# A change to a kernel

A Trainium2 kernel in Tile. Each change is traced through the code before it is run; then its result is given, and at the end why.

## The inputs

From the reference program:

~~~python
D_MODEL = 1024
BATCH = 1
SEQ = 256
DEPTH = 2
N_EVEN = (DEPTH + 1) // 2
N_ODD = DEPTH // 2
A_QK_DIM = 64
A_V_DIM = 2 * A_QK_DIM
A_WIDTH = D_MODEL // 2
A_HEADS = A_WIDTH // A_V_DIM
ROPE_DIM = A_QK_DIM // 4
ROPE_THETA = 500000.0
Q_BLOCK = 128
B_WIDTH = D_MODEL // 2
B_HEADS = 8
B_HEAD_DIM = B_WIDTH // B_HEADS
CONV_WIDTH = 4
LRU_C = 8.0
IN_WIDTH = 3 * A_WIDTH + 2 * B_WIDTH
POOL_WINDOWS = (2, 4, 8, 16)
POOL_GROUPS = len(POOL_WINDOWS)
POOL_GROUP_DIM = D_MODEL // POOL_GROUPS
FFN_DIM = 2816
N_EXPERTS = 8
TOP_K = 2
EXPERT_DIM = 3584
NORM_EPS = 1e-6
SUBLN_EPS = 1e-5
kernel_name = "hybrid_diffattn_rglru_pool_moe"
~~~

The reference program's inputs, by name, type and shape:

~~~text
x: float32 [1, 256, 1024]
ln_mix_even: float32 [1, 1024]
w_in_even: float32 [1, 1024, 2560]
lam_q1: float32 [1, 64]
lam_k1: float32 [1, 64]
lam_q2: float32 [1, 64]
lam_k2: float32 [1, 64]
subln_g: float32 [1, 128]
conv_w: float32 [1, 4, 512]
conv_b: float32 [1, 512]
rg_wa: float32 [1, 8, 64, 64]
rg_ba: float32 [1, 8, 64]
rg_wx: float32 [1, 8, 64, 64]
rg_bx: float32 [1, 8, 64]
rg_lam: float32 [1, 512]
w_out_even: float32 [1, 1024, 1024]
ln_ffn_even: float32 [1, 1024]
ffn_wg: float32 [1, 1024, 2816]
ffn_wu: float32 [1, 1024, 2816]
ffn_wd: float32 [1, 2816, 1024]
ln_mix_odd: float32 [1, 1024]
pool_w: float32 [1, 4, 256, 256]
pool_scale: float32 [1, 1024]
ln_ffn_odd: float32 [1, 1024]
router_w: float32 [1, 1024, 8]
moe_wg: float32 [1, 8, 1024, 3584]
moe_wu: float32 [1, 8, 1024, 3584]
moe_wd: float32 [1, 8, 3584, 1024]
final_g: float32 [1024]
~~~

## The kernel

This version passes the check below. Parts that the changes do not touch are left out, as marked.

~~~python
import math
from contextlib import ExitStack
import numpy as np
import concourse.bass as bass
import concourse.tile as tile
from concourse import mybir
from concourse._compat import with_exitstack
F32 = mybir.dt.float32
F32R = mybir.dt.float32r
BF16 = mybir.dt.bfloat16
I32 = mybir.dt.int32
AF = mybir.ActivationFunctionType
OP = mybir.AluOpType
AX = mybir.AxisListType
P = 128
S = 256
D = 1024
KD = D // P
NT = S // P
W = 2048
# ... lines 21 to 23 left out
E = 8
ED = 3584
C0, C1 = 64, 32
CAP = C0 + C1
EP = ED // 512
WINDOWS = (2, 4, 8, 16)
NEG = -1.0e30
RA, RB, HB = 5, 5, 5
# ... lines 32 to 36 left out
C_MASK, C_TRI, C_ONE, C_IOTA, C_ROPE, C_BAND = 0, 128, 256, 384, 512, 576
NB = 3 * 4 * P
C_END = C_BAND + NB
Q_LNE, Q_LNF, Q_LNO, Q_LNR, Q_SUB, Q_CW, Q_CB, Q_BA, Q_BX, Q_LAM = 0, 8, 16, 24, 32, 33, 49, 53, 57, 61
Q_ID = 65
# ... lines 42 to 45 left out
def hybrid_kernel(ctx, tc, x, cst, prm, row, gate, rtr, w_in, w_out, w_gu, w_dn, w_pool, m_gu, m_dn, out):
# ... lines 47 to 49 left out
    keep = ctx.enter_context(tc.tile_pool(name="keep", bufs=1))
    raws = ctx.enter_context(tc.tile_pool(name="raws", bufs=RA))
    halves = ctx.enter_context(tc.tile_pool(name="halves", bufs=HB))
    ps_ctx = ExitStack()
    ps = ps_ctx.enter_context(tc.tile_pool(name="ps", bufs=1, space=bass.MemoryType.PSUM))
    def bank(tag, name):
        return ps.tile([P, 512], F32, tag=tag, name=name, bufs={"acc": 4, "gu": 3, "tp": 1}[tag])
    h = keep.tile([P, NT, D], F32, name="h")
    cs = keep.tile([P, C_BAND], F32, name="cs")
# ... lines 59 to 61 left out
    ident = pr[:, Q_ID:Q_ID + P]
# ... lines 63 to 66 left out
    act.activation(warm, warm, AF.Copy)
    def keep_warm(n, src):
        b = bank("gu", "warm")
        for _ in range(n):
            pe.matmul(b[:, 0:src.shape[-1]], src[:, 0:P], src, start=True, stop=True)
# ... lines 72 to 74 left out
    for c in range(FC + 1):
        if c < FC:
            order += [("gu", w_gu[2 * c]), ("gu", w_gu[2 * c + 1])]
# ... lines 78 to 80 left out
    N = E * EP
    for n in range(N + 1):
        if n < N:
# ... lines 84 to 87 left out
    raw, split, at = {}, {}, {"load": 0, "piece": 0}
    slots = [(raws, None)] * RA
    class Two:
        def __init__(self):
            self.t = [halves.tile([P, W // 2], F32, tag=t_, name="two" + t_) for t_ in ("hi", "lo")]
        def tile(self, *a, **k):
            return self.t
# ... lines 95 to 97 left out
        def tile(self, *a, **k):
            return self.t
    def more_slots(new):
        slots[:0] = [(s_, None) for s_ in new]
    def load_to(n):
        while at["load"] < min(n, len(order)):
            i = at["load"]
            r = slots.pop(0)[0]
            if hasattr(r, "tile"):
                slots.append((r, i))
                r = r.tile([P, W], F32, tag="raw", name=f"raw{i}")
            cut = 2 if i < 2 or isinstance(r, list) else 4 if i == len(order) - 1 else 1
            for a in range(cut):
                if i == 0 and a:
                    sp.dma_start(h[:, :, 512:1024], x.rearrange("(t p) d -> p t d", p=P)[:, :, 512:1024])
                s_ = slice(a * W // cut, (a + 1) * W // cut)
                sp.dma_start(r[a] if isinstance(r, list) else r[:, s_], order[i][1][:, s_])
            raw[i] = r
            at["load"] += 1
    def load_free():
        while slots[0][1] is None or slots[0][1] in used or (slots[0][1], 1) in split:
# ... lines 119 to 123 left out
    def split_half(i, a, eng=None):
        if i >= MOE0 or (i, a) in split:
            return
        s_ = slice(a * W // 2, (a + 1) * W // 2)
        r = raw[i][:, s_]
        hi, lo = split[i, a] = [halves.tile([P, W // 2], F32R, tag=tag, name=f"{tag}{i}{a}") for tag in ("hi", "lo")]
        eng = eng or (pool if on_pool(i, a) else dve)
        act.activation(hi, r, AF.Copy)
        eng.tensor_tensor(lo, r, hi.bitcast(F32), op=OP.subtract)
    def blocks(i, width):
        n = W // 2 // width
        return lambda b: [lambda u=u: split[i, b // n][u][:, b % n * width:(b % n + 1) * width] for u in range(2)]
    def run_parts(parts, splits, jobs, eng):
        for q, mms in enumerate(parts):
# ... lines 138 to 143 left out
            for dst, l, r, start, stop in mms:
                l, r = (v_() if callable(v_) else v_ for v_ in (l, r))
                pe.matmul(dst, l, r, start=start, stop=stop)
    def run_piece(products, jobs=None, when=(0, 2), eng=None, parts=4):
# ... lines 148 to 151 left out
        n = len(mms) // parts
        load_free()
        lead = 2 * i + 4
        run_parts([mms[q * n:(q + 1) * n] for q in range(parts)], {q: [divmod(lead + a, 2)] for a, q in enumerate(when)},
# ... lines 156 to 164 left out
    def halve(dh, dl, src, scale=None):
        if scale is None:
            act.activation(dh, src, AF.Copy)
            dve.tensor_sub(dl, src, dh.bitcast(F32))
        else:
            act.activation(dh, src, AF.Copy, scale=scale)
            dve.scalar_tensor_tensor(dl, src, scale, dh.bitcast(F32), op0=OP.mult, op1=OP.subtract)
    nwt = keep.tile([P, 2, 8], F32, name="nwt")
    def rstd_steps(dst, v_):
        t_ = nwt[:, 1, 0:v_.shape[-1]]
        return [lambda: dve.tensor_scalar(dst.bitcast(I32), v_.bitcast(I32), -0.5, float(0x5F1FFFF9), op0=OP.mult, op1=OP.add),
                lambda: dve.scalar_tensor_tensor(t_, dst, -0.703952253, dst, op0=OP.mult, op1=OP.mult),
                lambda: dve.tensor_mul(t_, t_, v_),
                lambda: dve.scalar_tensor_tensor(dst, t_, 0.703952253 * 2.38924456, dst, op0=OP.add, op1=OP.mult),
                lambda: dve.scalar_tensor_tensor(t_, dst, HALLEY, dst, op0=OP.mult, op1=OP.mult),
                lambda: dve.tensor_mul(t_, t_, v_),
# ... lines 181 to 183 left out
    rs = keep.tile([P, NT], F32, name="rs")
    idb = keep.tile([P, P], BF16, name="idb")
    def squares(j, ts=range(NT), src=h):
        for t in ts:
            act.activation(junk, src[:, t, j * 512:(j + 1) * 512], AF.Square, scale=1.0 / 32, accum_out=ssq[:, t, j:j + 1])
    def rs_steps():
        v_ = nwt[:, 0, 0:NT]
        return [lambda: dve.scalar_tensor_tensor(v_, ssq[:, :, 0], 1e-6, ssq[:, :, 1], op0=OP.add, op1=OP.add)] + rstd_steps(rs, v_)
    def finish_rs():
        for step in rs_steps():
            step()
    def new_xt(name):
        return [keep.tile([P, KD, S], F32R, tag="x" + p, name=name + p, bufs=2) for p in "hl"]
    def transpose_pair(kk, tag="gu"):
        b = bank(tag, f"xt{kk}").rearrange("p (k s) -> p k s", k=2)
        for k2 in range(2):
            for t in range(NT):
                k = 2 * kk + k2
                pe.transpose(b[:, k2, t * P:(t + 1) * P], h[:, t, k * P:(k + 1) * P], ident)
        return b
    def halve_pair(kk, b, dst, gain, between=None, on_dve=False):
        ks = [(2 * kk + k2, b[:, k2, :]) for k2 in range(2)]
        for k, src in ks:
            if on_dve:
                dve.tensor_scalar(dst[0][:, k, :], src, gain[:, k:k + 1], None, op0=OP.mult)
            else:
                act.activation(dst[0][:, k, :], src, AF.Copy, scale=gain[:, k:k + 1])
        for k, src in ks:
            dve.scalar_tensor_tensor(dst[1][:, k, :], src, gain[:, k:k + 1], dst[0][:, k, :].bitcast(F32),
# ... lines 213 to 217 left out
    rsr = keep.tile([P, S], F32, tag="row", name="rsr")
    def rs_row_a(p):
        rows_["dg"] = p.tile([P, NT, P], F32, tag="dg", name="dg", bufs=1)
        for t in range(NT):
            dve.tensor_scalar(rows_["dg"][:, t, :], ident, rs[:, t:t + 1], None, op0=OP.mult)
    def rs_row_b():
        b = bank("tp", "rsr")
        for t in range(NT):
            pe.matmul(b[:, t * P:(t + 1) * P], cs[:, C_ONE:C_ONE + P], rows_["dg"][:, t, :], start=True, stop=True)
        act.activation(rsr, b[:, 0:S], AF.Copy)
    load_to(2)
    rows_ = {}
    with tc.tile_pool(name="mix", bufs=1) as mx:
        load_to(3)
        lq = mx.tile([P, 256], F32, name="lq")
        sp.dma_start(lq, row[:, R_LQ:R_END].to_broadcast([P, 256]))
        sp.dma_start(cs, cst[:, 0:C_BAND])
# ... lines 235 to 241 left out
        bs = [transpose_pair(kk) for kk in range(2)]
        for kk in range(2):
            halve_pair(kk, bs[kk], xt, lne, on_dve=kk == 1)
        split_half(0, 0)
        def rest_of_x():
            bs = [transpose_pair(kk) for kk in range(2, 4)]
            split_half(0, 1, dve)
            for kk in range(2):
                halve_pair(kk + 2, bs[kk], xt, lne)
            split_half(1, 0)
            squares(0)
            squares(1)
            split_half(1, 1)
            finish_rs()
            rs_row_a(mx)
        maskb = mx.tile([P, NT, 512], BF16, name="maskb")
        xb = mx.tile([P, 4, S + 4], F32, name="xb")
# ... lines 259 to 270 left out
        def prepare_more():
            act.activation(z, z, AF.Exp, scale=-1.0)
            dve.tensor_reduce(lv[:, 0:2], lq[:, 0:128].rearrange("p (a d) -> p a d", a=2), axis=AX.X, op=OP.add)
# ... lines 274 to 288 left out
        def prepare_c():
# ... lines 290 to 292 left out
            pool.tensor_copy(idb, ident)
            pool.memset(maskb[:, 1, :], 0.0)
            for i in range(4):
                pool.tensor_copy(maskb[:, 0, i * P:(i + 1) * P], cs[:, C_MASK:C_MASK + P])
                if i % 2:
                    pool.tensor_copy(maskb[:, 1, i * P:(i + 1) * P], cs[:, C_MASK:C_MASK + P])
        def channels(b):
            return P, lambda w: [(b[:, c, :], w(KD * c + k)[u], xt[t_][:, k, :], k == 0 and i == 0, k == KD - 1 and i == 2)
                                 for c in range(2) for i, (u, t_) in enumerate(PARTS) for k in range(KD)]
        def first_channels(bs):
            return P, lambda w: [(bs[c][:, 0:S], w(2 * k + c)[u], xt[t_][:, k, :], k == 0 and i == 0, k == KD - 1 and i == 2)
                                 for k4 in range(2) for i, (u, t_) in enumerate(PARTS) for c in range(2)
                                 for k in range(4 * k4, 4 * k4 + 4)]
        def tokens(bs, a):
            return 512, lambda w: [(bs[t], xt[t_][:, 4 * a + k, t * P:(t + 1) * P], w(k)[u], 4 * a + k == 0 and i == 0,
                                    4 * a + k == KD - 1 and i == 2)
# ... lines 309 to 311 left out
        cv = mx.tile([P, 4, S], F32, name="cv")
        qk = mx.tile([P, NT, 2, 512], F32, name="qk")
        v = mx.tile([P, NT, 512], F32, name="v")
        qkT = [mx.tile([P, H, S], F32, name=f"{n}T") for n in "qk"]
        def xb_out(ch, b):
            dve.tensor_tensor(xb[:, ch, 4:], b, rsr, op=OP.mult)
        def conv(ch):
            act.activation(cv[:, ch, :], xb[:, ch, 4:], AF.Identity, bias=pr[:, Q_CB + ch:Q_CB + ch + 1],
                           scale=pr[:, Q_CW + 12 + ch:Q_CW + 13 + ch])
            for j in range(3):
                i = Q_CW + j * 4 + ch
                dve.scalar_tensor_tensor(cv[:, ch, :], xb[:, ch, 1 + j:1 + j + S], pr[:, i:i + 1], cv[:, ch, :],
                                         op0=OP.mult, op1=OP.add)
        ri = mx.tile([P, 2, 4, S], F32, name="ri")
        gbank = {}
        def gates_a(g, cc):
            b = gbank[g, cc] = bank("gu", f"g{g}{cc}").rearrange("p (c s) -> p c s", c=2)
# ... lines 329 to 336 left out
        la = mx.tile([P, 4, S], F32, name="la")
        th = mx.tile([P, 4, S], F32, name="th")
        a2, rec = ri[:, 0], th
        fl = "p c s -> p (c s)"
        def lru_a():
            for ch in range(4):
                act.activation(la[:, ch, :], ri[:, 0, ch, :], AF.Exp, scale=nsp[:, ch:ch + 1])
                act.activation(th[:, ch, :], ri[:, 0, ch, :], AF.Tanh, scale=psp[:, ch:ch + 1])
# ... lines 345 to 354 left out
        def qk_out(bs, a, t):
            act.activation(qk[:, t, a, :], bs[t], AF.Copy, scale=rs[:, t:t + 1])
        def v_out(bs, t):
            act.activation(v[:, t, :], bs[t], AF.Copy, scale=rs[:, t:t + 1])
        def rope(t, a):
            r0 = C_ROPE + t * 32
            r_ = mx.tile([P, 2, 8, 16], F32, name="rt", bufs=2)
            q8 = qk[:, t, a, :].rearrange("p (g d) -> p g d", d=64)[:, :, 0:16]
            co = cs[:, r0:r0 + 16].rearrange("p (o c) -> p o c", o=1).to_broadcast([P, 8, 16])
            dve.tensor_tensor(r_[:, 0], q8, co, op=OP.mult)
            for half in range(2):
                sn = cs[:, r0 + 16 + 8 * half:r0 + 24 + 8 * half].rearrange("p (o c) -> p o c", o=1).to_broadcast([P, 8, 8])
# ... lines 367 to 369 left out
        def qkT_a(a, hp):
            b = qb[a, hp] = bank("gu", f"qkT{a}{hp}").rearrange("p (h s) -> p h s", h=2)
            for h2 in range(2):
                for t in range(NT):
                    hd = 2 * hp + h2
                    pe.transpose(b[:, h2, t * P:(t + 1) * P], qk[:, t, a, hd * P:(hd + 1) * P], ident)
# ... lines 376 to 382 left out
        def scores_a(g):
            t, h0, hs = GROUPS[g]
            nk = (t + 1) * P
            bb = sb[g] = [bank("gu" if g == 1 else "acc", f"sc{t}{h0}{m}") for m in range(2)]
# ... lines 387 to 392 left out
        def scores_b(g):
            t, h0, hs = GROUPS[g]
            for m in range(2):
                gs = slice(4 * m + h0, 4 * m + h0 + hs)
                dve.tensor_reduce(mxs[:, t, gs], sb[g][m].rearrange("p (h s) -> p h s", h=hs), axis=AX.X, op=OP.max)
# ... lines 398 to 400 left out
        def scores_c(g):
            t, h0, hs = GROUPS[g]
            nk = (t + 1) * P
            for i in range(hs):
                e = es[t, h0 + i] = mx.tile([P, 2, S], F32, name="ex", bufs=4)
                for m in range(2):
                    c = 4 * m + h0 + i
                    act.activation(e[:, m, 0:nk], sb[g][m][:, i * nk:(i + 1) * nk], AF.Exp, bias=nmx[:, t, c:c + 1],
                                   scale=0.125, accum_out=sums[:, t, c:c + 1])
# ... lines 410 to 422 left out
        def weights_a(g):
            t, h0, hs = GROUPS[g]
            b = wb[g] = bank("tp" if g == 1 else "gu", f"wT{g}")
            n = t + 1
            for i in range(hs):
                for kt in range(n):
                    pe.transpose(b[:, (i * n + kt) * P:(i * n + kt + 1) * P], es[t, h0 + i][:, 0, kt * P:(kt + 1) * P], ident)
# ... lines 430 to 433 left out
        def values_a(t):
            o = ob[t] = bank("gu", f"o{t}")
# ... lines 436 to 449 left out
        def values_d(t):
            m = nrm[:, 1, 4 * t:4 * t + 4].rearrange("p (h o) -> p h o", o=1).to_broadcast([P, H, P])
# ... lines 452 to 455 left out
        def outT_a(hp):
            b = qb[2, hp] = bank("gu", f"oT{hp}").rearrange("p (h s) -> p h s", h=2)
            for h2 in range(2):
                for t in range(NT):
                    hd = 2 * hp + h2
                    pe.transpose(b[:, h2, t * P:(t + 1) * P], qk[:, t, 0, hd * P:(hd + 1) * P], ident)
# ... lines 462 to 473 left out
        run_piece(first_channels(x0), {2: [rest_of_x]}, (6, 9), parts=12)
        run_piece(channels(x1), {2: [rs_row_b, F(xb_out, 0, x0[0][:, 0:S]), F(xb_out, 1, x0[1][:, 0:S])], 2.5: [prepare_a, F(conv, 0), F(conv, 1)]}, (2, 3))
# ... lines 476 to 495 left out
                                  0.5: [F(scores_c, 2), F(scores_d, 1), F(weights_b, 0, dve.tensor_copy)],
                                  1: [F(scores_d, 2)]})
        late_jobs[0] = {0: [F(weights_a, 1), F(v_out, bv, 0), F(v_out, bv, 1)], 1: [F(weights_b, 1, act.copy), F(weights_a, 2)],
                        2: [F(values_a, 0), F(weights_b, 2, act.copy)], 2.5: [F(gb_b, 2)],
                        3: [F(values_b, 0), F(values_a, 1)], 3.5: [F(gb_b, 3)]}
        late_jobs[1] = {0: [F(values_b, 1), values_c], 2: [F(values_d, 0), F(values_d, 1)],
                        3: [F(outT_a, 0), F(outT_a, 1), F(outT_b, 0), F(outT_b, 1)]}
        acc, het = {}, {}
        def out_products(pc):
            if pc == 0:
                for n in range(2):
                    for t in range(NT):
                        acc[t, n] = bank("acc", f"wo{t}{n}")
            k0 = (4, 6, 0, 2)[pc]
            return 512, lambda w: [(acc[t, n], mt[t_][:, k0 + k, t * P:(t + 1) * P], w(2 * n + k)[u],
                                    pc == 0 and k == 0 and i == 0, pc == 3 and k == 1 and i == 2)
                                   for n in range(2) for t in range(NT) for k in range(2) for i, (u, t_) in enumerate(PARTS)]
        for pc in range(2):
            run_piece(out_products(pc), late_jobs[pc])
    late = ctx.enter_context(tc.tile_pool(name="late", bufs=1))
    rawb = ctx.enter_context(tc.tile_pool(name="rawb", bufs=RB))
    work_ctx = ExitStack()
    work = work_ctx.enter_context(tc.tile_pool(name="work", bufs=2))
    xt = new_xt("xf")
    def add_half(n, t):
        hv = h[:, t, n * 512:(n + 1) * 512]
        dve.tensor_add(hv, hv, acc[t, n])
    def norm_pair(kk, gain, dst, between=()):
        halve_pair(kk, transpose_pair(kk), dst, gain, between)
    run_piece(out_products(2))
    lnf = pr[:, Q_LNF:Q_LNF + 8]
    run_piece(out_products(3), {2: [F(add_half, 0, 0), F(add_half, 0, 1)], 3: [F(norm_pair, 0, lnf, xt), F(norm_pair, 1, lnf, xt)]})
    rt_ = late.tile([P, 7, NT, E], F32, name="rt_")
    lg, rank, cmb, pos, off, tmp8, sgn = (rt_[:, i] for i in range(7))
    gt = late.tile([P, 3, NT], F32, name="gt")
    cnt = late.tile([P, E], F32, name="cnt")
# ... lines 532 to 538 stand in the diff
    lower = late.tile([P, NT, E, E], BF16, name="lower")
    rw = late.tile([P, KD, E], F32, name="rw")
    ba = late.tile([P, W], F32R, tag="band", name="ba").rearrange("p (b g s) -> p b g s", g=4, s=P)
    bah, bal = ba[:, 0:3], ba[:, 3]
    def load_late():
        sp.dma_start(rw, rtr)
        ps_ = late.tile([P, D], F32, tag="hl", name="ps_")
        sp.dma_start(ps_, row[:, R_PS:R_PS + D].to_broadcast([P, D]))
        rows_["ps"] = ps_.rearrange("p (a g c) -> p a g c", a=2, g=2)
        bn = late.tile([P, NB], F32, tag="hh", name="bn")
        sp.dma_start(bn, cst[:, C_BAND:C_END])
        rows_["band"] = bn.rearrange("p (b g s) -> p b g s", g=4, s=P)
    def bands():
        for i in range(3):
            pool.tensor_copy(bah[:, i], rows_["band"][:, i])
        pool.tensor_tensor(bal, rows_["band"][:, 0], bah[:, 0].bitcast(F32), op=OP.subtract)
        pool.tensor_copy(trib, cs[:, C_TRI:C_TRI + 2 * P].rearrange("p (a s) -> p a s", a=2))
        for k in range(KD):
            pool.tensor_scalar(rw[:, k, :], rw[:, k, :], pr[:, Q_LNR + k:Q_LNR + k + 1], None, op0=OP.mult)
        i8 = iota[:, 0:E]
        for t in range(NT):
            dve.tensor_tensor(lower[:, t], i8.rearrange("p (a b) -> p a b", a=1).to_broadcast([P, E, E]),
                              i8.rearrange("p (a b) -> p a b", b=1).to_broadcast([P, E, E]), op=OP.is_lt)
    def scale_pool(a):
        v_ = raw[MOE0 - 1][:, a * W // 2:(a + 1) * W // 2].rearrange("p (g k c) -> p g k c", g=2, k=2)
        for k in range(2):
            pool.tensor_tensor(v_[:, :, k, :], v_[:, :, k, :], rows_["ps"][:, a], op=OP.mult)
    def gate_up(bs, first):
        if first:
            return P, lambda w: [(bs[g], w(2 * k + g)[u], xt[t_][:, k, :], k == 0 and i == 0, k == KD - 1 and i == 2)
                                 for k4 in range(2) for g in range(2) for i, (u, t_) in enumerate(PARTS)
                                 for k in range(4 * k4, 4 * k4 + 4)]
        return P, lambda w: [(bs[g], w(KD * g + k)[u], xt[t_][:, k, :], k == 0 and i == 0, k == KD - 1 and i == 2)
                             for g in range(2) for i, (u, t_) in enumerate(PARTS) for k in range(KD)]
    def down(c):
        ht = het.pop(c)
# ... lines 575 to 581 left out
    def hidden(j, bs, eng=pool):
        c, k = divmod(j, 2)
        if k == 0:
            het[c] = [work.tile([P, 2, S], F32R, name=n, bufs=2) for n in ("heth", "hetl")]
        th_, tl_ = het[c]
        gu = work.tile([P, 2, S], F32, name="gu_", bufs=1)
        sg = work.tile([P, S], F32, name="sg", bufs=1)
        he = work.tile([P, S], F32, name="he", bufs=1)
        for g in range(2):
            dve.tensor_tensor(gu[:, g, :], bs[g], rsr, op=OP.mult)
        act.activation(sg, gu[:, 0, :], AF.Silu)
        eng.tensor_tensor(he, sg, gu[:, 1, :], op=OP.mult)
        act.activation(th_[:, k, :], he, AF.Copy)
# ... lines 595 to 598 left out
    first = [[bank("acc", f"gu{j}{g}")[:, 0:S] for g in range(2)] for j in range(2)]
    run_two([gate_up(bs, True) for bs in first],
            {0: [load_late], 1: [F(norm_pair, 2, lnf, xt), F(norm_pair, 3, lnf, xt)], 1.5: [F(squares, 0)], 2.5: [F(squares, 1)],
             3.5: [finish_rs, F(rs_row_a, work)]})
    for j in range(2, 2 * FC):
        b = bank("gu", f"gu{j}")
        bs = [b[:, g * S:(g + 1) * S] for g in range(2)]
# ... lines 606 to 615 left out
        run_piece(gate_up(bs, False), jobs)
        prev = bs
        if j == 2 * FC - 1:
            more_slots([Again(keep.tile([P, W], F32, tag="xl", name="spare", bufs=2))])
        if j % 2:
            run_piece(down(j // 2 - 1), {0: [F(hidden, j, bs, dve)]} if j == 2 * FC - 1 else None)
# ... lines 622 to 624 left out
    run_piece(down(FC - 1), {1.5: [F(add_half, 0, 0)], 2: [F(squares, 0, (0,))], 2.5: [F(add_half, 0, 1)],
                             3: [F(squares, 0, (1,)), F(add_half, 1, 0), F(squares, 1, (0,))]}, (0,), pool)
    tb = [transpose_pair(kk) for kk in range(2)]
# ... lines 628 to 631 left out
    squares(1, (1,))
# ... lines 633 to 636 left out
    work = ctx.enter_context(tc.tile_pool(name="experts", bufs=2))
    hh, hl = (late.tile([P, NT, D], F32R, tag=t_, name=t_) for t_ in ("hh", "hl"))
# ... lines 639 to 645 left out
                                    for i, (u, t_) in enumerate(PARTS[::2] + PARTS[1:2]) for k2 in range(2)]
    def mixed_out(t, n):
        ns = slice(n * 512, (n + 1) * 512)
        halve(hh[:, t, ns], hl[:, t, ns], pz[t, n], rs[:, t:t + 1])
    def band(t, n):
        b = pd[t, n] = bank("acc", f"pd{t}{n}")
        for g2 in range(2):
            g = 2 * n + g2
            gs = slice(g * 256, (g + 1) * 256)
            if t == 0:
                terms = ((bah[:, 0, g, :], hh[:, 0, gs]), (bah[:, 0, g, :], hl[:, 0, gs]), (bal[:, g, :], hh[:, 0, gs]))
            else:
                terms = ((bah[:, 1, g, :], hh[:, 0, gs]), (bah[:, 1, g, :], hl[:, 0, gs]),
                         (bah[:, 2, g, :], hh[:, 1, gs]), (bah[:, 2, g, :], hl[:, 1, gs]))
            for i, (l, r) in enumerate(terms):
                pe.matmul(b[:, g2 * 256:(g2 + 1) * 256], l, r, start=i == 0, stop=i == len(terms) - 1)
    def band_out(t, n):
        hv = h[:, t, n * 512:(n + 1) * 512]
        dve.tensor_add(hv, hv, pd[t, n])
    run_piece(pool_products, {0: [F(halve_pair, 3, tb[3], xp, lno)], 1.5: [F(mixed_out, 0, 0)],
                              2.5: [F(mixed_out, 1, 0)], 3.5: [F(mixed_out, 0, 1)]}, eng=pool)
    hT = keep.tile([P, KD, S], F32, tag="xh", name="hT", bufs=2)
    mixed_out(1, 1)
    def logits(b):
        for t in range(NT):
            for k in range(KD):
                pe.matmul(b[:, t * E:(t + 1) * E], hT[:, k, t * P:(t + 1) * P], rw[:, k, :], start=k == 0, stop=k == KD - 1)
    ones = cs[:, C_ONE:C_ONE + P].bitcast(BF16)
    for n in range(2):
        for t in range(NT):
            band(t, n)
    load_free()
    more_slots([Two() for _ in range(HB)])
    more_slots([Again(late.tile([P, W], F32, tag="hl", name="sparehl"))])
    more_slots([Again(keep.tile([P, W], F32, tag="x" + t_, name="spare" + t_, bufs=2)) for t_ in "lh"])
# ... lines 681 to 686 stand in the diff
        band_out(t, 1)
    dve.tensor_copy(hT[:, 2:4, :], tb[1])
# ... lines 689 to 700 stand in the diff
    dve.tensor_tensor(ahead[:, :, :, 1, :], other, own, op=OP.is_gt)
    dve.tensor_tensor(ahead[:, :, :, 0, :], ahead[:, :, :, 0, :], lower, op=OP.mult)
    dve.tensor_reduce(rank, ahead, axis=AX.XY, op=OP.add)
    dve.tensor_scalar(mskb, rank, 1.5, None, op0=OP.is_lt)
    pp_ = bank("acc", "pos")
    pe.matmul(pp_[:, 0:E], trib[:, 0, :], mskb[:, 0, :], start=True, stop=True)
    pe.matmul(pp_[:, E:2 * E], trib[:, 1, :], mskb[:, 0, :], start=True, stop=False)
    pe.matmul(pp_[:, E:2 * E], trib[:, 0, :], mskb[:, 1, :], start=False, stop=True)
    for t in range(NT):
# ... lines 710 to 716 stand in the diff
        dve.tensor_mul(tmp8, sgn, lg)
        dve.tensor_reduce(gt[:, 0], tmp8, axis=AX.X, op=OP.add)
# ... lines 719 to 731 stand in the diff
    ps2 = ctx.enter_context(tc.tile_pool(name="ps2", bufs=1, space=bass.MemoryType.PSUM))
    def bank2(tag, name, bufs=1):
        return ps2.tile([P, 512], F32, tag=tag, name=name, bufs=bufs)
# ... lines 735 to 759 stand in the diff
        for k in range(4):
            for t in range(NT):
                pe.matmul(v_[:, k], h[:, t, (4 * k4 + k) * P:(4 * k4 + k + 1) * P], s_[:, t, :], start=t == 0, stop=t == NT - 1)
        return v_
    def gather_c(x_, k4, b):
# ... lines 765 to 805 stand in the diff
        for i in range(3):
            pe.transpose(b[:, i * P:(i + 1) * P], sg[:, i, :], ident)
        het[n] = work.tile([P, 3, P], F32, name="het", bufs=2)
        act.copy(het[n].rearrange("p a c -> p (a c)"), b[:, 0:3 * P])
    def down_main(n, c):
        e, p = divmod(n, EP)
        if p == 0 and c == 0:
            y_[e] = bank2("y", "y")
        for r in range(2):
            for j in range(2):
                pe.matmul(y_[e][j * C0:(j + 1) * C0], het[n][:, r, c * C0:(c + 1) * C0], block(DOWN[n] + c, (2 * j + r) * 512),
# ... lines 817 to 844 stand in the diff
            ho[0] = late.tile([P, NT, D], F32, tag="hh", name="ho")
        for j in range(2):
            ns = slice(j * 512, (j + 1) * 512)
            dve.tensor_add(ho[0][:, t, ns], (h if first else ho[0])[:, t, ns], bs[j])
    MOE = [MOE0 + 6 * n - 2 * (n > 0) for n in range(N)]
# ... lines 850 to 856 stand in the diff
    fr = keep.tile([P, S], F32, tag="row", name="fr")
    fg = {}
    def final_gain(j):
        b = misc(f"fg{j}")
# ... lines 861 to 899 stand in the diff
    def finished(i):
        used.add(i)
# ... lines 902 to 919 stand in the diff
                results(n // EP - 1)
# ... lines 921 to 970 stand in the diff
            for i in range(4):
                w = whole(m_gu[(e * EP + p) * 4 + i])
                for kk in range(2):
                    for c in range(2):
                        k = 2 * i + kk
                        pe.matmul(bs[c], x_[:, k, :], w[:, (2 * kk + c) * 512:(2 * kk + c + 1) * 512], start=k == 0, stop=k == KD - 1)
            for c in range(2):
# ... lines 978 to 985 stand in the diff
                ht = work.tile([P, 3, P], F32, tag="het", name="hto", bufs=2)[:, 0:2]
                act.copy(ht, b[:, 0:2 * P].rearrange("p (a c) -> p a c", a=2))
                for j in range(2):
                    b = misc(f"yo{j}")
                    for k in range(2):
                        pe.matmul(b, ht[:, k, :], w[:, (2 * j + k) * 512:(2 * j + k + 1) * 512], start=k == 0, stop=k == 1)
                    dve.tensor_add(y[:, j], y[:, j], b)
        for t in range(NT):
            for j in range(2):
                b = misc(f"so{j}")
# ... lines 996 to 1001 stand in the diff
            for r in range(2):
                rest_of(e_, r)
        norm_out()
def constants():
    c = np.zeros((P, C_END), np.float32)
    i = np.arange(P)
    c[:, C_MASK:C_MASK + P] = np.where(i[None, :] <= i[:, None], 0.0, NEG)
    c[:, C_TRI:C_TRI + P] = i[:, None] < i[None, :]
    c[:, C_ONE:C_ONE + P] = 1.0
    c[:, C_IOTA:C_IOTA + P] = i[None, :]
    inv = np.float32(500000.0) ** (-np.arange(0, 16, 2, dtype=np.float32) / np.float32(16))
    for t in range(NT):
        ang = ((i + t * P).astype(np.float32)[:, None] * inv[None, :]).astype(np.float32)
        co, si = np.cos(ang), np.sin(ang)
        c[:, C_ROPE + 32 * t:C_ROPE + 32 * t + 32] = np.concatenate([co, co, -si, si], 1)
    src, dst = np.arange(S)[:, None], np.arange(S)[None, :]
    bands = [[], [], []]
    for w in WINDOWS:
        inside = (src <= dst) & (src > dst - w)
        a = inside / np.minimum(dst + 1, w) - (src == dst)
        for i, (r, q) in enumerate(((0, 0), (0, P), (P, P))):
            bands[i].append(a[r:r + P, q:q + P])
    c[:, C_BAND:C_END] = np.concatenate(sum(bands, []), 1)
    return c
def cols(a, n):
    return np.asarray(a).reshape(n, P).T
def rows(w, k):
    kt = w.shape[0] // P
    return w.reshape(kt // k, k, P, w.shape[1]).transpose(0, 2, 1, 3).reshape(kt // k, P, -1)
def wide_rows(w):
    return w.reshape(-1, 2, P, 2, 512).transpose(0, 2, 3, 1, 4).reshape(-1, P, W)
def channel_pairs(w):
    return w.reshape(KD, P, -1, 2, P).transpose(2, 1, 3, 0, 4).reshape(-1, P, W)
def by_row(w):
    return w.reshape(-1, P, 2, KD, P).transpose(0, 1, 3, 2, 4).reshape(-1, P, W)
def layout(i):
    g = {k: np.asarray(v) for k, v in i.items()}
    prm = np.concatenate([cols(g["ln_mix_even"], 8), cols(g["ln_ffn_even"], 8), cols(g["ln_mix_odd"], 8),
                          cols(g["ln_ffn_odd"], 8),
                          cols(g["subln_g"], 1), cols(g["conv_w"], 16), cols(g["conv_b"], 4), cols(g["rg_ba"], 4),
# ... lines 1042 to 1054 left out
    both = np.stack([g[n][0].reshape(E, 4, 2, P, EP, 2, 2, P) for n in ("moe_wg", "moe_wu")], 7)
    m_gu = both.transpose(0, 4, 1, 3, 2, 5, 6, 7, 8).reshape(-1, P, W)
    both = np.stack([g[n][0].reshape(KD, P, 2 * FC, P) for n in ("ffn_wg", "ffn_wu")], 0)
    w_gu = both.transpose(3, 2, 0, 1, 4).reshape(2 * FC, P, W)
    w_gu = np.concatenate([by_row(w_gu[:2]), w_gu[2:]], 0)
    w_dn = wide_rows(g["ffn_wd"][0])
    w_pool = g["pool_w"][0].reshape(4, 2, P, 256).transpose(2, 0, 1, 3).reshape(1, P, W)
    m_dn = wide_rows(g["moe_wd"][0].reshape(E * ED, D))
    rtr = g["router_w"][0].reshape(KD, P, E).transpose(1, 0, 2)
# ... lines 1064 to 1066 left out
def kernel(**inputs):
# ... lines 1068 to 1074 left out
    o = nc.dram_tensor("out_0", (S, D), F32, kind="ExternalOutput").ap()
# ... lines 1076 to 1078 left out
    return np.asarray(r.results[0]["out_0"]).reshape(1, S, D)
~~~

## The check

Each version is built for the chip and then run in the instruction-level simulator with its race detector on. The run must end, and the outputs must be finite and agree with the reference within bounds. A version can fail by a data race, a semaphore race, a deadlock, NaN or inf, wrong values, a read of memory that it has not written, or a refusal by the build. The simulator fills memory that was never written with NaN and refuses most reads of bytes that still belong to an earlier tile. Tile gives a tile its slot at its first write; tiles of one tag take their slots in the order in which the code first writes them, while other ready work may be reordered; a deadlock over slots is found when the kernel is built.

## Change 1, to the kernel above

~~~diff
--- before.py
+++ after.py
@@ -532,7 +532,6 @@
     most = late.tile([P, 1], I32, name="most")
     mskb = late.tile([P, NT, E], BF16, name="mskb")
     full = late.tile([P, E], I32, name="full")
-    sc2 = late.tile([P, NT, E, 2], F32, name="sc2")
     iota = cs[:, C_IOTA:C_IOTA + P]
     trib = late.tile([P, 2, P], BF16, name="trib")
     ahead = late.tile([P, NT, E, 2, E], BF16, name="ahead")
@@ -681,6 +680,7 @@
     load_free()
     for t in range(NT):
         band_out(t, 0)
+    squares(0)
     tb = [transpose_pair(kk) for kk in range(2)]
     act.copy(hT[:, 0:2, :], tb[0])
     for t in range(NT):
@@ -689,12 +689,13 @@
     tb = [transpose_pair(kk) for kk in range(2, 4)]
     act.copy(hT[:, 4:6, :], tb[0])
     dve.tensor_copy(hT[:, 6:8, :], tb[1])
+    squares(1)
+    finish_rs()
     lgb = bank("tp", "lg")
     logits(lgb)
     more_slots([Again(keep.tile([P, W], F32, tag="xh", name="spare3", bufs=2))])
     load_free()
     keep_warm(WARM[0], ones)
-    squares(0)
     dve.tensor_copy(lg, lgb[:, 0:NT * E].rearrange("p (t e) -> p t e", t=NT))
     other, own = (lg.rearrange("p t (a b) -> p t a b", **{n: 1}).to_broadcast([P, NT, E, E]) for n in "ab")
     dve.tensor_tensor(ahead[:, :, :, 0, :], other, own, op=OP.is_equal)
@@ -710,7 +711,6 @@
         pe.matmul(pp_[:, 2 * E:3 * E], trib[:, 1, :], mskb[:, t, :], start=t == 0, stop=t == NT - 1)
     keep_warm(WARM[1], ones)
     dve.tensor_scalar(off, mskb, 512.0, -512.0, op0=OP.mult, op1=OP.add)
-    squares(1)
     def slot_scalars_a():
         dve.tensor_scalar(sgn, rank, 0.0, 2.0, op0=OP.is_equal, op1=OP.mult)
         dve.tensor_sub(sgn, sgn, mskb)
@@ -719,13 +719,9 @@
         dve.tensor_mul(gt[:, 0], gt[:, 0], rs)
     def slot_scalars_b():
         act.activation(gt[:, 1], gt[:, 0], AF.Tanh, scale=0.5)
-        one8 = cs[:, C_ONE:C_ONE + E]
-        for t in range(NT):
-            dve.tensor_scalar(sc2[:, t, :, 0], one8, rs[:, t:t + 1], None, op0=OP.mult)
         for t in range(NT):
             dve.scalar_tensor_tensor(cmb[:, t, :], sgn[:, t, :], gt[:, 1, t:t + 1], mskb[:, t, :], op0=OP.mult, op1=OP.add)
-        for t in range(NT):
-            dve.tensor_scalar(sc2[:, t, :, 1], cmb[:, t, :], rs[:, t:t + 1], 0.5, op0=OP.mult, op1=OP.mult)
+        dve.tensor_scalar(cmb, cmb, 0.5, None, op0=OP.mult)
     dve.tensor_add(pos, off, pp_[:, 0:2 * E].rearrange("p (t e) -> p t e", t=NT))
     dve.tensor_copy(cnt, pp_[:, 2 * E:3 * E])
     ps_ctx.close()
@@ -735,25 +731,28 @@
     def misc(name):
         return bank2("misc", name, 2)
     lnr = pr[:, Q_LNR:Q_LNR + 8]
-    sel, xe, scl, het, y_ = {}, {}, {}, {}, {}
+    xe, het, y_ = {}, {}, {}
     yt = late.tile([P, W], F32, tag="band", name="yt")
     ysb, selT = yt[:, 0:1024].rearrange("p (a c) -> p a c", a=2), yt[:, 1024:1536].rearrange("p (a s) -> p a s", a=2)
+    selr = late.tile([P, NT, P], F32, name="selr")
+    selg = yt[:, 1536:2048].rearrange("p (t m s) -> p t m s", t=NT, m=2)
     go, yo = bank2("go", "go"), bank2("yo", "yo")
-    pool.memset(ysb, 0.0)
-    for b in (go, yo):
-        pe.matmul(b, ysb[:, 0, 0:P], ysb[:, 0], start=True, stop=True)
+    act.activation(go[:, 0:2 * P], iota.rearrange("p (o s) -> p o s", o=1).to_broadcast([P, 2, P]), AF.Copy, scale=0.0)
+    act.activation(yo, iota.rearrange("p (o s) -> p o s", o=1).to_broadcast([P, 4, P]), AF.Copy, scale=0.0)
     def counted():
-        dve.tensor_reduce(gt[:, 2, 0:1], cnt, axis=AX.X, op=OP.max)
-        dve.tensor_copy(most, gt[:, 2, 0:1])
+        dve.tensor_reduce(tmp8[:, 0, 0:1], cnt, axis=AX.X, op=OP.max)
+        dve.tensor_copy(most, tmp8[:, 0, 0:1])
+        dve.tensor_copy(gt[:, 2], rs)
         dve.tensor_scalar(full, cnt, C0 + 0.5, None, op0=OP.is_gt)
     def gather_a(e):
-        s_ = sel[e] = (yt[:, 1536:2048].rearrange("p (t m s) -> p t m s", t=NT, m=2) if e % 2 else
-                       late.tile([P, NT, 2, P], F32, tag="sel", name="sel"))
+        for t in range(NT):
+            dve.tensor_scalar(selr[:, t, 0:CAP], iota[:, 0:CAP], pos[:, t, e:e + 1], rs[:, t:t + 1], op0=OP.is_equal, op1=OP.mult)
+    def gates(e):
         for t in range(NT):
             for m, (a, c) in enumerate(((0, C0), (C0, C1))):
-                dve.tensor_scalar(s_[:, t, m].rearrange("p (o s) -> p o s", s=c),
+                dve.tensor_scalar(selg[:, t, m].rearrange("p (o s) -> p o s", s=c),
                                   iota[:, a:a + c].rearrange("p (o s) -> p o s", o=1).to_broadcast([P, P // c, c]),
-                                  pos[:, t, e:e + 1], None, op0=OP.is_equal)
+                                  pos[:, t, e:e + 1], cmb[:, t, e:e + 1], op0=OP.is_equal, op1=OP.mult)
     def gather_b(s_, k4):
         b, n = misc("xe"), s_.shape[-1]
         v_ = b[:, 0:4 * n].rearrange("p (k s) -> p k s", k=4)
@@ -765,41 +764,34 @@
         n = b.shape[-1]
         dve.tensor_tensor(x_[:, 4 * k4:4 * k4 + 4, :], b,
                           lnr[:, 4 * k4:4 * k4 + 4].rearrange("p (k o) -> p k o", o=1).to_broadcast([P, 4, n]), op=OP.mult)
-    def each_slot(s_):
-        return s_.rearrange("p t m s -> p t (m s)")[:, :, P - C0:P + C1]
-    def slot_scales(e):
-        b = misc("sl")
-        for m in range(2):
-            for t in range(NT):
-                pe.matmul(b[:, 2 * m:2 * m + 2], sel[e][:, t, m], sc2[:, t, e, :], start=t == 0, stop=t == NT - 1)
-        scl[e] = work.tile([P, 4], F32, name="scl", bufs=2)
-        dve.tensor_copy(scl[e], b[:, 0:4])
     gates_of = lambda b: b.rearrange("p (r g c) -> p r g c", g=2, c=P)
     def block(i, j, n=512):
         r = raw[i]
         return r[j // 1024][:, j % 1024:j % 1024 + n] if isinstance(r, list) else r[:, j:j + n]
-    def gate_up_main(n, b, i):
+    def gate_up_main(n, b, k):
         x_ = xe[n // EP % 2]
-        for kk in range(2):
-            for c in range(2):
-                k = 2 * i + kk
-                pe.matmul(b[c * C0:(c + 1) * C0], x_[:, k, 0:C0], block(MOE[n] + i, (2 * kk + c) * 512), start=k == 0, stop=k == KD - 1)
+        for c in range(2):
+            pe.matmul(b[c * C0:(c + 1) * C0], x_[:, k, 0:C0], block(MOE[n] + k // 2, (k % 2 * 2 + c) * 512), start=k == 0, stop=k == 1)
     big = {}
     def gate_up_more(n):
         x_ = xe[n // EP % 2]
-        with tc.If(big[n // EP] > 0, preferred_fallthrough_block=True):
-            for k in range(KD):
-                for c in range(2):
-                    for r in range(2):
-                        q = (2 * c + r) * C1
-                        pe.matmul(go[q:q + C1, 0:2 * P], x_[:, k, C0:CAP], block(MOE[n] + k // 2, (k % 2 * 2 + c) * 512 + r * 2 * P, 2 * P),
-                                  start=k == 0, stop=k == KD - 1)
+        for k in range(KD):
+            for c in range(2):
+                for r in range(2):
+                    q = (2 * c + r) * C1
+                    pe.matmul(go[q:q + C1, 0:2 * P], x_[:, k, C0:CAP], block(MOE[n] + k // 2, (k % 2 * 2 + c) * 512 + r * 2 * P, 2 * P),
+                              start=k == 0, stop=k == KD - 1)
+    def more(parts):
+        for e in sorted({n // EP for _, n in parts}):
+            with tc.If(big[e] > 0, preferred_fallthrough_block=True):
+                for f, n in parts:
+                    if n // EP == e:
+                        f(n)
     def hidden_a(n, b):
-        s4 = scl[n // EP]
         sg = work.tile([P, 3, P], F32, name="sg", bufs=2)
-        for v_, g_, a in ((sg[:, 0:2], gates_of(b), 0), (sg[:, 2:3], gates_of(go[:, 0:2 * P]), 2)):
-            act.activation(v_, g_[:, :, 0, :], AF.Silu, scale=s4[:, a:a + 1])
-            dve.scalar_tensor_tensor(v_, v_, s4[:, a + 1:a + 2], g_[:, :, 1, :], op0=OP.mult, op1=OP.mult)
+        for v_, g_ in ((sg[:, 0:2], gates_of(b)), (sg[:, 2:3], gates_of(go[:, 0:2 * P]))):
+            act.activation(v_, g_[:, :, 0, :], AF.Silu)
+            dve.tensor_tensor(v_, v_, g_[:, :, 1, :], op=OP.mult)
         return sg
     def hidden_b(n, sg):
         b = bank2("tp", "tp")
@@ -817,28 +809,27 @@
                           start=p == c == r == 0, stop=p == EP - 1 and c == r == 1)
     def down_more(n):
         e, p = divmod(n, EP)
-        with tc.If(big[e] > 0, preferred_fallthrough_block=True):
-            for r in range(2):
-                for j in range(2):
-                    for c in range(2):
-                        q = (2 * j + c) * C1
-                        pe.matmul(yo[q:q + C1], het[n][:, 2, (2 * c + r) * C1:(2 * c + r + 1) * C1], block(DOWN[n] + c, (2 * j + r) * 512),
-                                  start=p == r == 0, stop=p == EP - 1 and r == 1)
+        for r in range(2):
+            for j in range(2):
+                for c in range(2):
+                    q = (2 * j + c) * C1
+                    pe.matmul(yo[q:q + C1], het[n][:, 2, (2 * c + r) * C1:(2 * c + r + 1) * C1], block(DOWN[n] + c, (2 * j + r) * 512),
+                              start=p == r == 0, stop=p == EP - 1 and r == 1)
     def results(e):
+        dve.tensor_copy(ysb[:, 1], yo)
         act.copy(ysb[:, 0], y_[e])
-        dve.tensor_copy(ysb[:, 1], yo)
-    def scatter_a(s_):
+    def scatter_a():
         b = misc("st")
         for t in range(NT):
             for m in range(2):
-                pe.transpose(b[:, m * S + t * P:m * S + (t + 1) * P], s_[:, t, m], ident)
+                pe.transpose(b[:, m * S + t * P:m * S + (t + 1) * P], selg[:, t, m], ident)
         dve.tensor_copy(selT.rearrange("p a s -> p (a s)"), b)
     ho = {}
-    def scatter_b(t, n=2):
-        bs = [misc(f"sc{t}{j}") for j in range(2)]
-        for m in range(n):
+    def scatter_b(t, room=lambda name: misc(name)):
+        bs = [room(f"sc{t}{j}") for j in range(2)]
+        for m in (1, 0):
             for j in range(2):
-                pe.matmul(bs[j], selT[j * C0:(j + 1) * C0, m, t * P:(t + 1) * P], ysb[j * C0:(j + 1) * C0, m], start=m == 0, stop=m == n - 1)
+                pe.matmul(bs[j], selT[j * C0:(j + 1) * C0, m, t * P:(t + 1) * P], ysb[j * C0:(j + 1) * C0, m], start=m == 1, stop=m == 0)
         return bs
     def scatter_c(t, bs, first=False):
         if not ho:
@@ -850,7 +841,6 @@
     DOWN = [MOE0 + 6 * n + 8 - 4 * (n == N - 1) for n in range(N)]
     at["piece"] = MOE0
     gather_a(0)
-    finish_rs()
     def load_big(e):
         big[e] = pe.value_load(full[0:1, e:e + 1], min_val=0, max_val=1)
     xe = [work.tile([P, KD, CAP], F32, name=f"xe{i}", bufs=1) for i in range(2)]
@@ -861,39 +851,44 @@
         for i in range(2):
             pe.matmul(b[:, i * S:(i + 1) * S], ident[0:4, 2 * j + i:2 * j + i + 1].to_broadcast([4, P]), fr[0:4], start=True, stop=True)
         act.copy(fg[0][:, j * 512:(j + 1) * 512], b)
-    bs = [gather_b(each_slot(sel[0]), k4) for k4 in range(2)]
+    bs = [gather_b(selr[:, :, 0:CAP], k4) for k4 in range(2)]
     for k4 in range(2):
         gather_c(xe[0], k4, bs[k4])
     jobs, gb_, sc_ = {}, {}, {}
     def do(n, q, f, *a):
         jobs.setdefault((n, q), []).append(F(f, *a))
     def gather_next(e, k4):
-        gb_[k4] = gather_b(each_slot(sel[e]), k4)
+        gb_[k4] = gather_b(selr[:, :, 0:CAP], k4)
     def gathered(e, k4):
         gather_c(xe[e % 2], k4, gb_[k4])
     def scatter_next(t):
         sc_[t] = scatter_b(t)
     def scattered(e, t):
         scatter_c(t, sc_[t], e == 0)
+    def late_gains():
+        fg[0] = raws.tile([P, W], F32, tag="raw", name="fg")
+        for j in range(2):
+            final_gain(j)
     do(0, 2, slot_scalars_a)
     do(0, 2, slot_scalars_b)
     do(0, 2, counted)
-    do(0, 3, slot_scales, 0)
     do(0, 4, load_big, 0)
-    for e in range(1, E):
+    for e in range(E):
         n = e * EP
-        do(n - 4, 2, gather_a, e)
-        do(n - 3, 1, gather_next, e, 0)
-        do(n - 3, 3, gathered, e, 0)
-        do(n - 2, 1, gather_next, e, 1)
-        do(n - 2, 3, gathered, e, 1)
-        do(n - 1, 1, slot_scales, e)
-        do(n, 1, load_big, e)
-        do(n + 1, 0, lambda e=e: scatter_a(sel[e - 1]))
-        do(n + 1, 2, scatter_next, 0)
-        do(n + 1, 4, scattered, e - 1, 0)
-        do(n + 2, 1, scatter_next, 1)
-        do(n + 2, 3, scattered, e - 1, 1)
+        if e:
+            do(n - 4, 2, gather_a, e)
+            do(n - 3, 1, gather_next, e, 0)
+            do(n - 3, 3, gathered, e, 0)
+            do(n - 2, 1, gather_next, e, 1)
+            do(n - 2, 3, gathered, e, 1)
+            do(n, 1, load_big, e)
+            do(n + 1, 1, scatter_next, 0)
+            do(n + 1, 3, scattered, e - 1, 0)
+            do(n + 2, 1, scatter_next, 1)
+            do(n + 2, 3, scattered, e - 1, 1)
+        do(n + 3, 0, gates, e)
+        do(n + 4, 1, scatter_a)
+    do(N - 1, 1, late_gains)
     def due(n, q):
         for f in jobs.get((n, q), ()):
             f()
@@ -902,18 +897,20 @@
         load_free()
     for n in range(N):
         b = bank2("gu", f"mg{n}", 2)
-        for i in range(4):
-            due(n, i)
-            gate_up_main(n, b, i)
+        for k in range(KD):
+            if k % 2 == 0:
+                due(n, k // 2)
+            if k != 1:
+                gate_up_main(n, b, k)
         due(n, 4)
-        gate_up_more(n)
+        more([(gate_up_more, n)] + [(down_more, n - 1)] * (n > 0))
+        gate_up_main(n, b, 1)
         for i in range(4):
             finished(MOE[n] + i)
         sg = hidden_a(n, b)
         if n:
             for c in range(2):
                 down_main(n - 1, c)
-            down_more(n - 1)
             for c in range(2):
                 finished(DOWN[n - 1] + c)
             if n % EP == 0:
@@ -921,50 +918,43 @@
         hidden_b(n, sg)
         if n == EP:
             sp.dma_start(fr[0:4], row[:, R_FG:R_FG + D].rearrange("o (j c) -> (o j) c", j=4))
+    more([(down_more, N - 1)])
     for c in range(2):
         down_main(N - 1, c)
-    down_more(N - 1)
-    def norm_out():
+    def norm_out(ts=range(NT)):
         o = raws.tile([P, W], F32, tag="raw", name="out").rearrange("p (t d) -> p t d", t=NT)
-        fg[0] = raws.tile([P, W], F32, tag="raw", name="fg")
         js = [slice(j * 512, (j + 1) * 512) for j in range(2)]
-        for j in range(2):
-            final_gain(j)
-        for j in range(2):
-            squares(j, src=ho[0])
+        for t in ts:
+            for j in range(2):
+                squares(j, (t,), src=ho[0])
         finish_rs()
         for t in range(NT):
             for j in range(2):
                 dve.scalar_tensor_tensor(o[:, t, js[j]], ho[0][:, t, js[j]], rs[:, t:t + 1], fg[0][:, js[j]], op0=OP.mult, op1=OP.mult)
                 sp.dma_start(out[t * P:(t + 1) * P, js[j]], o[:, t, js[j]])
     results(E - 1)
-    scatter_a(sel[E - 1])
+    bs = [scatter_b(0), scatter_b(1, lambda name: bank2("gu", name, 2))]
     for t in range(NT):
-        scatter_c(t, scatter_b(t))
+        scatter_c(t, bs[t])
     norm_out()
     def whole(src):
         r = raws.tile([P, W], F32, tag="raw", name="over")
         sp.dma_start(r, src)
         return r
     def rest_of(e, r):
-        s_ = late.tile([P, NT, 2, P], F32, tag="sel", name="sel2").rearrange("p t m s -> p m t s")[:, 0]
-        s2 = work.tile([P, NT, 2], F32, name="s2", bufs=1)
+        s_ = selr
         x_ = rawb.tile([P, W], F32, tag="raw", name="x_")[:, 0:D].rearrange("p (k s) -> p k s", k=KD)
         y = rawb.tile([P, W], F32, tag="raw", name="y")[:, 0:D].rearrange("p (j c) -> p j c", j=2)
         dve.memset(y, 0.0)
         for t in range(NT):
             dve.tensor_scalar(s_[:, t, :], iota, pos[:, t, bass.ds(e, 1)], -float(CAP + r * P), op0=OP.subtract, op1=OP.is_equal)
-            dve.tensor_copy(s2[:, t, :], sc2[:, t, bass.ds(e, 1), :])
+            dve.tensor_scalar(selg[:, t, 0], s_[:, t, :], cmb[:, t, bass.ds(e, 1)], None, op0=OP.mult)
+            dve.tensor_scalar(s_[:, t, :], s_[:, t, :], rs1[:, t:t + 1], None, op0=OP.mult)
         for k4 in range(2):
             gather_c(x_, k4, gather_b(s_, k4))
-        b = misc("so")
-        for t in range(NT):
-            pe.matmul(b[:, 0:2], s_[:, t, :], s2[:, t, :], start=t == 0, stop=t == NT - 1)
-        s4 = work.tile([P, 4], F32, tag="scl", name="s4", bufs=2)
-        dve.tensor_copy(s4[:, 0:2], b[:, 0:2])
         b = misc("to")
         for t in range(NT):
-            pe.transpose(b[:, t * P:(t + 1) * P], s_[:, t, :], ident)
+            pe.transpose(b[:, t * P:(t + 1) * P], selg[:, t, 0], ident)
         dve.tensor_copy(selT[:, 0], b[:, 0:S])
         with tc.For_i(0, EP, 1) as p:
             bs = [bank2("gu", f"go{c}", 2) for c in range(2)]
@@ -978,8 +968,8 @@
                 w = whole(m_dn[(e * EP + p) * 2 + c])
                 sg = work.tile([P, 3, P], F32, tag="sg", name="sgo", bufs=2)[:, 0:2]
                 g_ = gates_of(bs[c])
-                act.activation(sg, g_[:, :, 0, :], AF.Silu, scale=s4[:, 0:1])
-                dve.scalar_tensor_tensor(sg, sg, s4[:, 1:2], g_[:, :, 1, :], op0=OP.mult, op1=OP.mult)
+                act.activation(sg, g_[:, :, 0, :], AF.Silu)
+                dve.tensor_tensor(sg, sg, g_[:, :, 1, :], op=OP.mult)
                 b = bank2("tp", "tpo")
                 for i in range(2):
                     pe.transpose(b[:, i * P:(i + 1) * P], sg[:, i, :], ident)
@@ -996,6 +986,7 @@
                 pe.matmul(b, selT[:, 0, t * P:(t + 1) * P], y[:, j], start=True, stop=True)
                 hv = ho[0][:, t, j * 512:(j + 1) * 512]
                 dve.tensor_add(hv, hv, b)
+    rs1 = gt[:, 2]
     many = nc.values_load(most[0:1, 0:1], min_val=0, max_val=S)
     with tc.If(many > CAP):
         with tc.For_i(0, E, 1) as e_:
~~~

### Trace

1. The diff in order.
- `sc2` is deleted. `squares(0)`, `squares(1)` and `finish_rs()` move ahead of `logits`.
- `slot_scalars_b` now ends with `cmb` times 0.5.
- `sel` and `scl` go. `selr` (late, [P,2,128]) is added, and `selg` becomes a view of `yt` columns 1536:2048.
- `go` and `yo` are zeroed by two ScalarE copies instead of a memset and matmuls.
- `counted` uses `tmp8` and saves `rs` in `gt[:, 2]`.
- `gather_a` multiplies by `rs`; a new `gates` multiplies by `cmb`.
- `gate_up_main` takes k, and k=1 goes last. `more` wraps the conditional matmuls, and `down_more(n-1)` moves ahead of `down_main(n-1)`.
- `hidden_a` loses its scales. `scatter_b` runs m=1 then m=0 and takes a bank maker.
- The jobs are re-timed, and `late_gains` allocates `fg` at (55,1). `rest_of` uses `selr`, `selg`, `cmb` and `rs1`.

2. Early norm. `squares(0)` follows the two `band_out(t, 0)` calls and `squares(1)` follows both `band_out(t, 1)` calls, so each reads finished halves of `h`. `finish_rs` overwrites `rs`, which `mixed_out` read last, at `mixed_out(1, 1)` earlier in the code. Tile tracks that write-after-read. The next writer of `rs` is `norm_out`, after all eight later `gather_a` calls.

3. Is the algebra the same? Before, the selection was 0/1, Silu took scale `rs`, and the up factor was `cmb*rs*0.5`. Now `selr` carries `rs`, so both gate and up inputs carry it, and `selg` carries `cmb*0.5` through the transpose into the scatter. The product is linear in `cmb`, so the value is unchanged. `cmb` is halved once at (0,2), and `gates(0)` runs at (3,0). It agrees.

4. Slots gathered. `each_slot` took columns 64:160 of (m s), which are slots 0..63 then 64..95. `selr[:, :, 0:CAP]` holds slots 0..95 in the same order. `gather_a` writes exactly 0:96 and `gather_b` reads 0:96; 4*96 = 384 columns fit the bank. `rest_of` writes all 128 columns before reading them. Nothing unwritten is read.

5. Who writes `yt`, now that the memset is gone? `selg`: `gates` writes both t and both m, P//c copies of c, so 128 columns each. `selT`: `scatter_a` fills four 128-column pieces of the bank, 512 in all, and copies all of it. `ysb[:, 1]` comes from the whole of `yo`, and `ysb[:, 0]` from `y_[e]`, whose two 64-partition halves are written. All are covered before `scatter_b`.

6. Zeroing of `go` and `yo`. If no expert is big, `hidden_a` still reads `go[:, 0:2P]` and `results` reads `yo`. ScalarE writes fp32 `iota*0.0` over those ranges, which the Trainium skill's PSUM page allows for 4-byte dtypes. Such writes do not change the has_written bits, but each later group opens with start: `k == 0` for `go`, `p == r == 0` for `yo`. The destination is [P,256] or [P,512] while the source is [P,2,P] or [P,4,P]: the counts agree, the ranks do not. Whether the builder insists on equal ranks is not printed; this stays a residual doubt.

7. k order in `gate_up_main`: 0, 2, 3, 4, 5, 6, 7, 1 with start at 0 and stop at 1. c=0 writes partitions 0..63 and c=1 64..127, so each start clears its own quadrants only. In between, `more` writes `go` and `yo`, other banks. k=1 uses `block(MOE[n] + 0, (2 + c) * 512)`, and `finished` comes after it. The eight terms are complete.

8. `more` by hand. n=0: only `gate_up_more(0)`, with `big[0]` loaded at (0,4) just before and `full` written at (0,2). n=7: sorted experts 0, 1; `down_more(6)` under `big[0]`, then `gate_up_more(7)` under `big[1]`, loaded at (7,1). `results(0)` reads `yo` later in n=7, and the next `down_more` into `yo` is at n=8. n=55: `down_more(54)` and `gate_up_more(55)`, then `down_more(55)` after the loop. `DOWN[n-1]` = MOE0+6n+2 directly follows `MOE[n]+3` = MOE0+6n+1; with at least ten slots (5 raws, 5 Two) it is already loaded. `het[n-1]` was written in iteration n-1. It closes.

9. Job timing. For expert e, n=7e: `gates` at (n+3,0), `scatter_a` at (n+4,1), `results(e)` at n+7, scatter at n+8 and n+9. The next `scatter_a` is at n+11, so `selT` lives long enough. The last ones are gates at 52 and transpose at 53, both below 56. The `misc` pair: at (n+4,1) the `st` bank is copied out at once and the gather takes another, read at (n+4,3). The final scatter takes two `misc` and two `gu` banks, whose earlier readers come before it.

10. Can `late_gains` deadlock over a raws slot? At (55,1) pieces up to 327 are finished, so with ten or more slots all 336 pieces (0..335) are issued. `fg` needs the oldest of the last five raws tiles, so a piece no later than 331. Pieces 328..331 are read by `gate_up_main(55)` and `gate_up_more(55)` on TensorE. ScalarE may stall at the `fg` copy, but those matmuls need no later ScalarE work: `het[54]` was copied by ScalarE ahead of it, and the `gu` bank was freed by `hidden_a(53)`. Only 334 and 335 need `het[55]`, and they cannot be the oldest of five. The slot comes free.

11. `fg` then stays live through the overflow block. One raws slot is pinned and four remain for `over`; Tile takes slots from a free pool, so the loop still turns. Both `norm_out` calls read the same `fg`.

12. Overflow path. `rs1 = gt[:, 2]` was copied in `counted` before `norm_out` rewrote `rs`. `selg[:, t, 0]` is formed from the 0/1 `s_` before `s_` is scaled. The dynamic `cmb` scalar has the form already used for `pos`. `tmp8` is last needed in `slot_scalars_a`, before `counted`.

13. Operands and space. The two pointer scalars `pos` and `rs`, or `pos` and `cmb`, are both fp32, so they have the same dtype, as the Trainium skill's VectorE page requires. `tensor_tensor(v_, v_, g_)` has one PSUM input. `late` loses 2 KiB and 128 B and gains 1 KiB.

14. Weighing: no step reached a failure. The riskiest new access is the `fg` write into a raws slot, closed by the piece bound in step 10. The rank mismatch of step 6 is the remaining doubt, a build matter. The forecast is that the version passes.

Verdict before the run: it passes the check (chance of passing: 80 in 100).

### Result

The version deadlocked.

~~~text
DeadlockException: Deadlock detected!
Tile over_8875 (needed by I-8816, BassTileLoopBlock from kernel.py::992) is waiting for a slot of tag 'raw' of pool 'raws' (bufs=5); only 1 of that tag's slots is held (by fg_8661), but this control-flow block can't start until as many are free as its body uses.
If the tiles on a line above must be live at the same time, raise bufs= for their tag or give some of them another tag.
  line 1067, in kernel: with tile.TileContext(nc) as tc:
~~~

## Trying a fix

The message says that `over_8875`, needed by a loop block, waits for tag 'raw' of pool 'raws' (bufs=5), with only `fg_8661` holding a slot. The block starts only when as many slots are free as its body uses. `whole` makes many `over` tiles in that body, so it likely asks for all 5, and 5 - 1 = 4 are free. The change took `fg` out of `norm_out` into `late_gains`, called once at (N - 1, 1). The `norm_out()` after the expert loop reads that same tile, so it cannot be released before the loop. A repair must end that lifetime at the first `norm_out` and supply gains afterwards. Calling `late_gains()` after the loop does both, keeps the early call and needs no further SBUF.

~~~diff
--- before.py
+++ after.py
@@ -993,4 +993,5 @@
             for r in range(2):
                 rest_of(e_, r)
+        late_gains()
         norm_out()
 def constants():
~~~

The early `fg` now has its last reader in the first `norm_out`, so all 5 raws slots can be free when the loop starts. After the loop the new `fg` and `out` need two slots, as they did before the change. `fr` stays live in `keep`, and `final_gain` finds its `misc` banks free. No space is added. What remains is a second fault that this build stop hid, such as a race or wrong values in the re-timed jobs. Chance of passing: 85 in 100.

The patched version passed the check.

The patched version built and passed, and it was not run on a chip. The patch cures the fault: it ends the lifetime of the early `fg` before the loop. Whether this run entered the overflow block is not shown. That path now builds the gains a second time, while the early call stays. The lifetime need not end at the first `norm_out`, as the try says it must: a tile for `fg` outside `raws` would also do, if SBUF has room.

## Why change 1 failed

The rule that decides the case comes from the message: a control-flow block starts only when as many slots of a tag are free as its body uses. By the line numbers of the diffs, line 992 is the outer loop, `with tc.For_i(0, E, 1) as e_:`. Its body calls `rest_of`, which holds the loop `with tc.For_i(0, EP, 1) as p:`. That inner body calls `whole` six times per trip, four for `m_gu` and two for `m_dn`. Six tiles rotating through five slots use all of them.

In the kernel before change 1 the same two loops stood, protected because `norm_out` made its own `fg` at each call, so none stayed live across them.

On a chip. The build stops while the instructions are being ordered, so no program exists and nothing reaches a chip.

The trace in hindsight. Step 11 met the exact place and closed it wrongly: "One raws slot is pinned and four remain for `over`; Tile takes slots from a free pool, so the loop still turns." It treated the loop body like straight-line code, which draws slots one by one. It also left the body's tiles uncounted against `RA` = 5.

The printed code showed the removed `fg[0] = raws.tile(...)` in `norm_out`, the single job at (55,1) and the second reader after the loop. The exact wording of the rule for slots comes from the message.

Step 10 examined whether `fg` could get its slot; the harm lay in keeping it. The rank doubt of step 6 is answered: the patched version keeps those two ScalarE copies, and it built. Step 14 then carried the error of step 11 into the forecast.

To carry over. When a tile stays live across a control-flow block whose body does not use it, count the slots of its tag that the block's body uses, nested blocks included, and compare them with `bufs` minus the slots held by such tiles; rotation inside the body does not help.
